# Reworked tail for the second sequence: the final transposes, squared sums, RMS normalisation and output stores interleaved with the last gate tiles

A Trainium2 kernel in raw Bass, reviewed for correctness before it was run.

## The reference

~~~python
import jax, jax.numpy as jnp
from jax import lax
import numpy as np
D_MODEL = 1024
BATCH = 1
SEQ = 512
DEPTH = 1
DEC_BATCH = 1
DEC_SEQ = 512
PAST_LEN = 128
MIX_WIDTH = D_MODEL
MLA_WIDTH = MIX_WIDTH // 2
POOL_WIDTH = MIX_WIDTH - MLA_WIDTH
N_HEADS = 8
QK_NOPE_DIM = 64
QK_ROPE_DIM = 32
QK_HEAD_DIM = QK_NOPE_DIM + QK_ROPE_DIM
V_HEAD_DIM = MLA_WIDTH // N_HEADS
Q_LORA_RANK = D_MODEL // 4
KV_LORA_RANK = D_MODEL // 8
ROPE_THETA = 10000.0
Q_BLOCK = 128
POOL_WINDOWS = (2, 4, 8, 16)
N_POOL_GROUPS = len(POOL_WINDOWS)
POOL_GROUP_DIM = POOL_WIDTH // N_POOL_GROUPS
IN_WIDTH = Q_LORA_RANK + KV_LORA_RANK + QK_ROPE_DIM + POOL_WIDTH
D_FF = 2816
CONV_WIDTH = 3
PLE_DIM = 256
EPS = 1e-6
kernel_name = 'hybrid_mla_pool_encoder'
def _rmsnorm(x, g):
    xf = x.astype(jnp.float32)
    y = xf * lax.rsqrt(jnp.mean(xf * xf, axis=-1, keepdims=True) + EPS)
    return (y * g.astype(jnp.float32)).astype(x.dtype)
def _rope_tables(seq_len, dim, dtype):
    inv = 1.0 / (ROPE_THETA ** (np.arange(0, dim, 2, dtype=np.float32) / dim))
    ang = np.arange(seq_len, dtype=np.float32)[:, None] * inv[None, :]
    emb = np.concatenate([ang, ang], axis=-1)
    return jnp.asarray(np.cos(emb), dtype), jnp.asarray(np.sin(emb), dtype)
def _rope(x, cos, sin):
    half = x.shape[-1] // 2
    rot = jnp.concatenate([-x[..., half:], x[..., :half]], axis=-1)
    return x * cos + rot * sin
def _attend(q_nope, q_rope, k_nope, k_rope, v):
    B, S, H, dn = q_nope.shape
    nb = S // Q_BLOCK
    scale = QK_HEAD_DIM ** -0.5
    def block(args):
        qn, qr = args
        s = jnp.einsum('bqhd,bkhd->bhqk', qn, k_nope) + jnp.einsum('bqhd,bkd->bhqk', qr, k_rope)
        pr = jax.nn.softmax(s.astype(jnp.float32) * scale, axis=-1).astype(v.dtype)
        return jnp.einsum('bhqk,bkhd->bqhd', pr, v)
    qn_b = q_nope.reshape(B, nb, Q_BLOCK, H, dn).transpose(1, 0, 2, 3, 4)
    qr_b = q_rope.reshape(B, nb, Q_BLOCK, H, QK_ROPE_DIM).transpose(1, 0, 2, 3, 4)
    out = lax.map(block, (qn_b, qr_b))
    return out.transpose(1, 0, 2, 3, 4).reshape(B, S, H * V_HEAD_DIM)
def _multiscale_pool(u, pool_w, pool_scale):
    B, S, C = u.shape
    uf = u.astype(jnp.float32)
    cs = jnp.concatenate([jnp.zeros((B, 1, C), jnp.float32), jnp.cumsum(uf, axis=1)], axis=1)
    t = np.arange(S)
    means = []
    for g, w in enumerate(POOL_WINDOWS):
        lo = np.clip(t - w // 2, 0, S)
        hi = np.clip(t - w // 2 + w, 0, S)
        c = cs[:, :, g * POOL_GROUP_DIM:(g + 1) * POOL_GROUP_DIM]
        cnt = jnp.asarray((hi - lo).astype(np.float32))[None, :, None]
        means.append((c[:, hi] - c[:, lo]) / cnt)
    pooled = jnp.stack(means, axis=2)
    diff = (pooled - uf.reshape(B, S, N_POOL_GROUPS, POOL_GROUP_DIM)).astype(u.dtype)
    mixed = jnp.einsum('bsgc,gcd->bsgd', diff, pool_w).reshape(B, S, C)
    return mixed * pool_scale
def _dwconv3(h, conv_w, conv_b):
    hp = jnp.pad(h, ((0, 0), (1, 1), (0, 0)))
    return hp[:, :-2] * conv_w[0] + h * conv_w[1] + hp[:, 2:] * conv_w[2] + conv_b
def _layer(x, p, norm1, w_in, q_a_norm, w_q_b, kv_a_norm, w_kv_b, pool_w, pool_scale, w_out,
           norm2, w_up, conv_w, conv_b, w_down, norm3, w_ple_gate, b_ple_gate, w_ple_proj):
    B, S, _ = x.shape
    h = _rmsnorm(x, norm1) @ w_in
    o1 = Q_LORA_RANK
    o2 = o1 + KV_LORA_RANK
    o3 = o2 + QK_ROPE_DIM
    c_q, c_kv, k_rope, u = h[..., :o1], h[..., o1:o2], h[..., o2:o3], h[..., o3:]
    q = jnp.einsum('bsr,rhd->bshd', _rmsnorm(c_q, q_a_norm), w_q_b)
    kv = jnp.einsum('bsr,rhd->bshd', _rmsnorm(c_kv, kv_a_norm), w_kv_b)
    q_nope, q_rope = q[..., :QK_NOPE_DIM], q[..., QK_NOPE_DIM:]
    k_nope, v = kv[..., :QK_NOPE_DIM], kv[..., QK_NOPE_DIM:]
    cos, sin = _rope_tables(S, QK_ROPE_DIM, x.dtype)
    q_rope = _rope(q_rope, cos[:, None, :], sin[:, None, :])
    k_rope = _rope(k_rope, cos, sin)
    attn = _attend(q_nope, q_rope, k_nope, k_rope, v)
    pool = _multiscale_pool(u, pool_w, pool_scale)
    x = x + jnp.concatenate([attn, pool], axis=-1) @ w_out
    up = _dwconv3(_rmsnorm(x, norm2) @ w_up, conv_w, conv_b)
    gate, val = up[..., :D_FF], up[..., D_FF:]
    x = x + (jax.nn.silu(gate) * val) @ w_down
    g = jax.nn.sigmoid(_rmsnorm(x, norm3) @ w_ple_gate + b_ple_gate)
    x = x + (p @ w_ple_proj) * g
    return x
def _trunk(x, p, norm1, w_in, q_a_norm, w_q_b, kv_a_norm, w_kv_b, pool_w, pool_scale, w_out,
           norm2, w_up, conv_w, conv_b, w_down, norm3, w_ple_gate, b_ple_gate, w_ple_proj, final_norm):
    for i in range(DEPTH):
        x = _layer(x, p[i], norm1[i], w_in[i], q_a_norm[i], w_q_b[i], kv_a_norm[i], w_kv_b[i],
                   pool_w[i], pool_scale[i], w_out[i], norm2[i], w_up[i], conv_w[i], conv_b[i],
                   w_down[i], norm3[i], w_ple_gate[i], b_ple_gate[i], w_ple_proj[i])
    return _rmsnorm(x, final_norm)
def setup_inputs(seed: int = 0) -> dict:
    key = jax.random.key(seed)
    ks = jax.random.split(key, 24)
    f32 = jnp.float32
    def nrm(k, shape, fan_in):
        return jax.random.normal(k, shape, f32) * (fan_in ** -0.5)
    def gain(k, shape):
        return 1.0 + 0.05 * jax.random.normal(k, shape, f32)
    L = DEPTH
    return {
        'x_prompt': jax.random.normal(ks[0], (BATCH, SEQ, D_MODEL), f32),
        'x_sample': jax.random.normal(ks[1], (DEC_BATCH, DEC_SEQ, D_MODEL), f32),
        'p_prompt': jax.random.normal(ks[2], (DEPTH, BATCH, SEQ, PLE_DIM), f32),
        'p_sample': jax.random.normal(ks[3], (DEPTH, DEC_BATCH, DEC_SEQ, PLE_DIM), f32),
        'norm1': gain(ks[4], (L, D_MODEL)),
        'w_in': nrm(ks[5], (L, D_MODEL, IN_WIDTH), D_MODEL),
        'q_a_norm': gain(ks[6], (L, Q_LORA_RANK)),
        'w_q_b': nrm(ks[7], (L, Q_LORA_RANK, N_HEADS, QK_HEAD_DIM), Q_LORA_RANK),
        'kv_a_norm': gain(ks[8], (L, KV_LORA_RANK)),
        'w_kv_b': nrm(ks[9], (L, KV_LORA_RANK, N_HEADS, QK_NOPE_DIM + V_HEAD_DIM), KV_LORA_RANK),
        'pool_w': nrm(ks[10], (L, N_POOL_GROUPS, POOL_GROUP_DIM, POOL_GROUP_DIM), POOL_GROUP_DIM),
        'pool_scale': gain(ks[11], (L, POOL_WIDTH)),
        'w_out': nrm(ks[12], (L, MIX_WIDTH, D_MODEL), MIX_WIDTH),
        'norm2': gain(ks[13], (L, D_MODEL)),
        'w_up': nrm(ks[14], (L, D_MODEL, 2 * D_FF), D_MODEL),
        'conv_w': nrm(ks[15], (L, CONV_WIDTH, 2 * D_FF), CONV_WIDTH),
        'conv_b': 0.02 * jax.random.normal(ks[16], (L, 2 * D_FF), f32),
        'w_down': nrm(ks[17], (L, D_FF, D_MODEL), D_FF),
        'norm3': gain(ks[18], (L, D_MODEL)),
        'w_ple_gate': nrm(ks[19], (L, D_MODEL, D_MODEL), D_MODEL),
        'b_ple_gate': 0.02 * jax.random.normal(ks[20], (L, D_MODEL), f32),
        'w_ple_proj': nrm(ks[21], (L, PLE_DIM, D_MODEL), PLE_DIM),
        'final_norm': gain(ks[22], (D_MODEL,)),
    }
def reference(x_prompt, x_sample, p_prompt, p_sample, norm1, w_in, q_a_norm, w_q_b, kv_a_norm, w_kv_b,
              pool_w, pool_scale, w_out, norm2, w_up, conv_w, conv_b, w_down, norm3, w_ple_gate,
              b_ple_gate, w_ple_proj, final_norm):
    y_prompt = _trunk(x_prompt, p_prompt, norm1, w_in, q_a_norm, w_q_b, kv_a_norm, w_kv_b, pool_w,
                      pool_scale, w_out, norm2, w_up, conv_w, conv_b, w_down, norm3, w_ple_gate,
                      b_ple_gate, w_ple_proj, final_norm)
    y_sample = _trunk(x_sample, p_sample, norm1, w_in, q_a_norm, w_q_b, kv_a_norm, w_kv_b, pool_w,
                      pool_scale, w_out, norm2, w_up, conv_w, conv_b, w_down, norm3, w_ple_gate,
                      b_ple_gate, w_ple_proj, final_norm)
    return (y_prompt, y_sample)
_drawn_inputs = setup_inputs
def setup_inputs(seed=0):
    import zlib
    import numpy as np
    out = dict(_drawn_inputs(seed))
    spreads = {}
    factors = {'q_a_norm': 8.0,
     'kv_a_norm': 8.0,
     'conv_b': 18.047,
     'norm3': 200.0,
     'b_ple_gate': 200.0,
     'pool_scale': 8.0,
     'norm2': 6.879,
     'p_prompt': 2.794,
     'p_sample': 2.796,
     'w_ple_gate': 3.976,
     'w_ple_proj': 2.785}
    for name, (base, spread) in spreads.items():
        noise = np.random.default_rng([zlib.crc32(name.encode()), seed]).standard_normal(out[name].shape)
        drawn = base * np.exp(spread * noise) if base else spread * noise
        out[name] = __import__('jax').numpy.asarray(drawn.astype(out[name].dtype))
    for name, factor in factors.items():
        out[name] = (out[name] * factor).astype(out[name].dtype)
    return out
~~~

## The kernel before

This version passed the check below.

Parts that the change does not touch are left out, as marked.

~~~python
from contextlib import ExitStack
import numpy as np
import concourse.bass as bass
from concourse import mybir
F32 = mybir.dt.float32
F32R = mybir.dt.float32r
ACT = mybir.ActivationFunctionType
ALU = mybir.AluOpType
AX_X = mybir.AxisListType.X
P = 128
D = 1024
S = 512
NSEQ = 2
KT = D // P
TT = S // P
Q_RANK, KV_RANK, ROPE, NOPE, V_DIM, HEADS = 256, 128, 32, 64, 64, 8
HEAD = NOPE + ROPE
POOL_WINDOWS = (2, 4, 8, 16)
PAD = 8
UB = S + 2 * PAD
FF = 2816
FT = FF // P
NPAIR = FT // 2
EPS = 1e-6
LINE = 16
N1 = 4 * 2 * FT
N2, N3, GQ = N1 + KT, N1 + 2 * KT, N1 + 3 * KT
GKV, PSC, BG = GQ + 2, GQ + 3, GQ + 7
NPAR = BG + KT
T_IN, T_POOL, T_ATT, T_OUT = 0, 6, 9, 17
POOL_TILE = {3: 2, 2: 3, 1: 4, 0: 7}
MIX_BANK = (6, 7, 4, 5, 6, 7, 6, 7)
T_UP = T_OUT + NSEQ * KT
T_DN = T_UP
NU = 7 * NPAIR
T_GATE = T_DN + NU
DN_G = (0, None, 2, None, None, 1, None)
DN_S = (None, 1, None, 2, 0, None, 3)
DN_W = ((0, 0), None, (1, 0), None, None, None, (1, 1))
DN_T = (None, 3, None, 1, 0, 2, None)
DN_FRESH = (0, 1, 4)
DN_ADD = ((1, 4), (1, 0), (0, 4), (0, 4), (0, 0), (1, 4))
# ... lines 43 to 46 left out
ACT_TURNED = (1, 3, 5, 7, 9)
ACT_SQUARES = 5
BANK = {"1": 0, "2": 0, "6": 1, "7": 1, "4": 1, "5": 2, "3": 2}
FRESH = ("1", "6", "5")
STEADY = ("1", "6", "5", "2", "7", "3", "4")
UP_SLOT = {"1": 0, "6": 1, "5": 2, "2": 3, "7": 0, "3": 1, "4": 2}
UP_COUNT = {"2": 1, "1": 2, "6": 3, "5": 4, "7": 5, "3": 6, "4": 7}
ENTRY = ("1", "5", "6", "2", "7", "3", "4")
PIECE = {"1": 0, "2": 4, "b": 8, "3": 12, "5": 16, "6": 20, "7": 24, "4": 28}
WHOLE_DONE = (1, 2, 4, 8)
def encoder(nc, x, p_in, w, y, consts):
    with ExitStack() as ctx:
        def sb(name, shape, dt=F32):
            return ctx.enter_context(nc.sbuf_tensor(name, shape, dt))
        def sem(name):
            return ctx.enter_context(nc.semaphore(name))
        par = sb("par", [P, LINE * -(-NPAR // LINE)])
        XT = sb("XT", [P, NSEQ * KT * S])
        XH = sb("XH", [P, NSEQ, KT, S], F32R)
        XL = sb("XL", [P, NSEQ, KT, S], F32R)
        XS = (1, 0)
        xt = XT[:, :].rearrange("p (s k t) -> p s k t", s=NSEQ, k=KT)
        R = sb("R", [P, NSEQ, S])
        ident = sb("ident", [P, P])
        ones = sb("ones", [P, P])
        WR = sb("WR", [P, 2, KT, P])
        WH = sb("WH", [P, 2, KT, P], F32R)
        WL = sb("WL", [P, 2, KT, P], F32R)
        diag = sb("diag", [P, TT, P])
        edge = sb("edge", [P, 4, 2 * PAD])
        V_COL, R_COL, SSX, NB, FS, FV, FR, HALF, CP = 0, 40, 80, 88, 100, 116, 124, 132, 140
        RS, RC = FS, FV
        col = sb("col", [P, LINE * -(-(CP + 32) // LINE)])
        SF = sb("SF", [P, LINE * -(-5124 // LINE)])
        with ExitStack() as tail:
            TL = tail.enter_context(nc.sbuf_tensor("TL", [P, 14 * D], F32))
        GHL = sb("GHL", [P, 2, 2, NSEQ, S], F32R)
        WDHL = sb("WDHL", [P, 2, 2, D], F32R)
        CHL = sb("CHL", [P, 2, 3, NSEQ, S], F32R)
        RB = sb("RB", [P, S])
        xtok = [v.rearrange("p (a d) -> p a d", a=TT) for v in (SF[:, 0:TT * D], TL[:, 0:TT * D])]
        prow = XT[:, 4096 - 512:4096].rearrange("p (a d) -> p a d", a=4)
        SQ = SF[:, 0:1024].rearrange("p (s t) -> p s t", s=NSEQ)
        SQT = SF[:, 1024:1536]
# ... lines 91 to 94 left out
        PD = XT[:, 0:4096].rearrange("p (s g t) -> p s g t", s=NSEQ, g=4)
        cs = XT[:, 4096:7168].rearrange("p (c s t) -> p c s t", c=3, s=NSEQ)
        PT = XT[:, :].rearrange("p (a k q) -> p a k q", a=4, k=TT)
        PB = [SF[:, 0:512], SF[:, 512:1024], SF[:, 4608:5120]]
        VB = [v.rearrange("p (k d) -> p k d", d=P) for v in (SF[:, 3072:4096], SF[:, 1536:2560])]
        QF = R
        QTMP = SQT
        DR = [SF[:, 2560:3072], diag[:, :, :].rearrange("p t q -> p (t q)")]
        QH, QL = GHL[:, 0], GHL[:, 1]
        KH = WDHL[:, 0].rearrange("p s (h t) -> p s h t", h=2)
        KL = WDHL[:, 1].rearrange("p s (h t) -> p s h t", h=2)
        AR = TL[:, 12 * D:14 * D].rearrange("p (a t) -> p a t", a=4)
        M1C = TL[:, 4 * D:6 * D].rearrange("p (a t) -> p a t", a=4)
        SB = XT[:, 0:4 * S].rearrange("p (a t) -> p a t", a=4)
        TB = XT[:, 4 * S:8 * S].rearrange("p (a t) -> p a t", a=4)
        SG = SF[:, 0:2048].rearrange("p (f s t) -> p f s t", f=2, s=NSEQ)
        CV = SF[:, 2048:3072].rearrange("p (s t) -> p s t", s=NSEQ)
        M5C = SF[:, 3072:4096].rearrange("p (f t) -> p f t", f=2)
        E1 = SF[:, 4096:5120].rearrange("p (f t) -> p f t", f=2)
        RAW = [WR, TL[:, 12 * D:14 * D].rearrange("p (a k m) -> p a k m", a=2, k=KT)]
# ... lines 115 to 133 left out
        flat_w = WDHL[:, :, :, :].rearrange("p a c t -> p a (c t)").rearrange("p a (k t) -> p a k t", k=4)
        MOVE = {"1": (XH[:, 0, 0:4], XL[:, 0, 0:4]), "2": (XH[:, 0, 4:8], XL[:, 0, 4:8]),
                "5": (XH[:, 1, 0:4], XL[:, 1, 0:4]), "3": (XH[:, 1, 4:8], XL[:, 1, 4:8]),
                "b": (flat_c[:, 0], flat_c[:, 1]),
                "6": (flat_g[:, 0], flat_g[:, 1]), "7": (flat_w[:, 0], flat_w[:, 1]), "4": (flat_c[:, 0], flat_c[:, 1])}
        RAWE = TL[:, 0:2 * D].rearrange("p (a k m) -> p a k m", a=2, k=KT)
        EWH, EWL = (WDHL[:, a].rearrange("p v (k m) -> p v k m", k=KT) for a in range(2))
        PTS = TL[:, 10 * D:12 * D].rearrange("p (a t) -> p a t", a=4)
        PTR = SF[:, 2048:4096].rearrange("p (a t) -> p a t", a=4)
        GH, GL = flat_g[:, 0], flat_g[:, 1]
        sq3 = [SF[:, 2052:2564], SF[:, 2564:3076]]
        ptok = TL[:, 8 * D:10 * D].rearrange("p (s t d) -> p s t d", s=NSEQ, t=TT)
        PLR = SF[:, 3076:3588].rearrange("p (a k m) -> p a k m", a=2, k=2)
        GZ = SF[:, 3588:4612].rearrange("p (a t) -> p a t", a=2)
        GS = [SF[:, 4612:5124], SF[:, 1540:2052]]
        PLH = WDHL[:, 0].rearrange("p k (a m) -> p a k m", m=P)
        PLL = WDHL[:, 1].rearrange("p k (a m) -> p a k m", m=P)
        PH, PL = (CHL[:, :, :, :, :].rearrange("p a c s t -> p (a c s t)")[:, b * D:(b + 2) * D].rearrange("p (k s t) -> p k s t", k=2, s=NSEQ)
                  for b in (0, 2))
        gain_row = TL[:, 0:D]
        OT = TL[:, D:4 * D].rearrange("p (a d) -> p a d", a=3)
        ps = [ctx.enter_context(nc.psum_tensor(f"ps{b}", [P, 512], F32)) for b in range(8)]
        xt_dram = nc.dram_tensor("xt_scratch", (P, NSEQ * KT * S), F32, kind="Internal").ap()
        pt_dram = nc.dram_tensor("pt_scratch", (P, 4 * S), F32, kind="Internal").ap()
        g_dram = nc.dram_tensor("g_scratch", (P, 3 * NPAIR * S), F32, kind="Internal").ap().rearrange("p (j c) -> p j c", j=3)
        s_dram = nc.dram_tensor("s_scratch", (P, NPAIR * 4 * S), F32, kind="Internal").ap()
        t_dram = nc.dram_tensor("t_scratch", (P, NPAIR * 4 * S), F32, kind="Internal").ap()
        ident_in, norm1_in, gains_in, taps_in, tabs_in, edge_in, row_in = (sem(n) for n in (
            "ident_in", "norm1_in", "gains_in", "taps_in", "tabs_in", "edge_in", "row_in"))
        lane_in = [sem(f"lane_in{i}") for i in range(2 * TT)]
        x_in, wd_in, g_in = lane_in, lane_in[:4], lane_in[4:]
        win_in = [sem(f"win_in{i}") for i in range(2)]
        ring_in = [sem(f"ring_in{i}") for i in range(2)]
        poolw_in, wq_in, wkv_in = sem("poolw_in"), sem("wq_in"), sem("wkv_in")
        ple_in = [sem(f"ple_in{i}") for i in range(2)]
        p_in_sem = sem("p_tokens_in")
        g_out = [sem(f"g_out{i}") for i in range(2)]
        s_sum, s_out, t_in, t_sum, t_out = (sem(n) for n in ("s_sum", "s_out", "t_in", "t_sum", "t_out"))
        xt_spilled = [sem(f"xt_spilled{i}") for i in range(2)]
        xt_back = [sem(f"xt_back{i}") for i in range(4)]
        out_done = [sem(f"out_done{i}") for i in range(3)]
        w_hi, w_lo, rot_done = sem("w_hi"), sem("w_lo"), sem("rot_done")
        consts_set, par_tr, par_copied = sem("consts_set"), sem("par_tr"), sem("par_copied")
# ... lines 177 to 201 left out
        tap1, tap0, conv_done, silu_done, g_ready = (sem(n) for n in (
            "tap1", "tap0", "conv_done", "silu_done", "g_ready"))
        cp_ready = sem("cp_ready")
        g_hi, g_lo, dn_tile, dn_ready, dn_free = (sem(n) for n in ("g_hi", "g_lo", "dn_tile", "dn_ready", "dn_free"))
        x3_sq, p_tr_ready, p_hi, p_lo = (sem(n) for n in ("x3_sq", "p_tr_ready", "p_hi", "p_lo"))
        pl_hi, pl_lo = sem("pl_hi"), sem("pl_lo")
        gate_ready, ple_ready, gz_ready, sig_ready, gp_ready, x4_ready = (sem(n) for n in (
            "gate_ready", "ple_ready", "gz_ready", "sig_ready", "gp_ready", "x4_ready"))
        f_tr, f_sq, f_sum, f_v, f_r, f_out = (sem(n) for n in ("f_tr", "f_sq", "f_sum", "f_v", "f_r", "f_out"))
        block = ctx.enter_context(nc.Block())
        def slot(n):
            return (n if n < T_GATE else n + 1) % 2
        def d_slot(n):
            return (n + 3) % 4
        def unit_done(n):
            p, k = divmod(n, NPAIR)
            return (dn_ready, 4 * p + 4) if k == NPAIR - 1 else (dn_tile, n - p + 1)
        def x_bank(u):
            return ps[(4, 5, 6, 2, 3)[u % 5]]
        def f_bank(g):
            return ps[[2, 3, 6, 7, 2, 3, 6, 7, 2, 3, 6, 7, 0, 1, 4, 5][g]]
        def mm3(pe, out, wh, wl, xh, xl, first, last, skip=False):
            pe.matmul(out, wh, xh, start=first, stop=False, skip_group_check=skip)
            pe.matmul(out, wh, xl, start=False, stop=False, skip_group_check=skip)
            return pe.matmul(out, wl, xh, start=False, stop=last, skip_group_check=skip)
        def p_buf(v):
            return PB[v % 3]
        def s_bank(v):
            return ps[(2, 3, 1)[v % 3]]
        def kv_place(i):
            return (slot(T_ATT), 5) if i == 0 else (slot(T_ATT + 1), 0)
        def split_kv_hi(act, i, free, count):
            a, b = kv_place(i)
            act.wait_ge(free, count)
            act.activation(WH[:, a, b:b + 2, :].rearrange("p c (h d) -> p h c d", h=2),
                           WR[:, a, b:b + 2, :].rearrange("p h (c d) -> p h c d", c=2), ACT.Copy).then_inc(w_hi, 1)
        def split_kv_lo(dve, i, count):
            a, b = kv_place(i)
            dve.wait_ge(w_hi, count + 1)
            for c in range(2):
                hi, lo = (v[:, a, b + c, :].rearrange("p (h d) -> p h d", h=2) for v in (WH, WL))
                ins = dve.tensor_tensor(lo, WR[:, a, b:b + 2, c * NOPE:(c + 1) * NOPE], hi.bitcast(F32), ALU.subtract)
            ins.then_inc(w_lo, 1)
        def split_w_hi(act, n, free, count, cols=KT, base=0):
            if free is not None:
                act.wait_ge(free, count)
            act.activation(WH[:, slot(n), base:cols, :], WR[:, slot(n), base:cols, :], ACT.Copy).then_inc(w_hi, 1)
        def split_w_lo(dve, n, count, cols=KT, base=0):
            dve.wait_ge(w_hi, count + 1)
            dve.tensor_tensor(WL[:, slot(n), base:cols, :], WR[:, slot(n), base:cols, :],
                              WH[:, slot(n), base:cols, :].bitcast(F32), ALU.subtract).then_inc(w_lo, 1)
        def diff_pair(q):
            g, s = 3 - q // 2, q % 2
# ... lines 255 to 298 left out
        def _(sp):
            sp.dma_start(ident[:, :], consts["ident"]).then_inc(ident_in, 16)
            cols_in = [320, 256, 416 + 3 * P, 416 + 2 * P, 416 + P, 0, None, 128, 416]
            def load_x(s, q):
                cols = slice(q * 2 * P, (q + 1) * 2 * P)
                sp.dma_start(xtok[s][:, :, cols], x[s].rearrange("(t p) d -> p t d", p=P)[:, :, cols]).then_inc(x_in[s * TT + q], 16)
            def first_in(n):
                sp.dma_start(WR[:, n, :, :], wtile(w["w_in"][:, cols_in[n]:cols_in[n] + P])).then_inc(win_in[n], 16)
# ... lines 307 to 477 left out
            for n in range(4, NU):
# ... lines 479 to 499 left out
                if n == 8:
                    sp.wait_ge(conv_done, 4 * FT)
                    sp.wait_ge(pt_out, 16)
                    sp.dma_start(SF[:, 2048:4096], pt_dram).then_inc(p_in_sem, 16)
            def store(s):
                for t in range(TT):
                    g = s * TT + t
                    sp.wait_ge(f_out, 2 * (g + 1))
                    sp.dma_start(y[s][t * P:(t + 1) * P, :], OT[:, g % 3, :]).then_inc(out_done[g % 3], 16)
            def gate_load(k):
                m, n = k % KT, T_GATE + k
                sp.wait_ge(w_lo, n - 1 if k else n - 2)
                sp.dma_start(WR[:, slot(n), :, :], wtile(w["w_ple_gate"][:, m * P:(m + 1) * P])).then_inc(ring_in[slot(n)], 16)
            def ple_load(k):
                m = k % KT
                if k >= 2:
                    sp.wait_ge(pl_lo, k - 1)
                else:
                    sp.wait_ge(p_lo, 4)
                sp.dma_start(PLR[:, k % 2], wtile(w["w_ple_proj"][:, m * P:(m + 1) * P])).then_inc(ple_in[k % 2], 16)
            for k in range(NSEQ * KT):
                gate_load(k)
                ple_load(k)
                if k == KT:
                    sp.wait_ge(dn_ready, 28)
                    sp.dma_start(gain_row, w["final_norm"].partition_broadcast(P)).then_inc(row_in, 16)
                if k == NSEQ * KT - 3:
                    store(0)
            store(1)
            for a in range(3):
                sp.wait_ge(out_done[a], 16 * ((NSEQ * TT + 2 - a) // 3))
        @block.tensor
        def _(pe):
            def x_unit(u):
                s, f = divmod(u, KT)
                pe.wait_ge(x_in[s * TT + f // 2], 16)
                if u >= 5:
                    pe.wait_ge(x_split, u - 4)
                b = x_bank(u)
                for t in range(TT):
                    ins = pe.transpose(b[:, t * P:(t + 1) * P], xtok[s][:, t, f * P:(f + 1) * P], ident[:, :])
                ins.then_inc(x_tr, 1)
            def in_tile(a, s, kts=range(KT), fresh=False):
                n = a + (a >= T_POOL)
                for k in kts:
                    if fresh:
                        pe.wait_ge(x_split, s * KT + k + 1)
                    ins = mm3(pe, ps[2 * (a % 2) + s][:, :], WH[:, slot(n), k, :], WL[:, slot(n), k, :],
                              XH[:, s, k, :], XL[:, s, k, :], k == 0, k == KT - 1)
                    if k == KT - 1:
                        ins.then_inc(acc_ready, 1)
            def mix(q):
# ... lines 552 to 573 left out
            pe.wait_ge(norm1_in, 16)
            pe.transpose(ps[7][:, 0:KT], prow[0:KT, 3, :], ident[0:KT, 0:KT]).then_inc(par_tr, 1)
            def unread(count):
                for _ in range(count):
# ... lines 578 to 588 left out
            rest = NPAR - N2
            pe.transpose(ps[7][:, 256:256 + rest], prow[0:rest, 2, :], ident[0:rest, 0:rest]).then_inc(par_tr, 1)
            pe.wait_ge(w_lo, 1)
            for k in range(KT):
# ... lines 593 to 912 left out
            for n in range(NU - 3, NU):
                down(n)
            def gate(k):
                s, m = divmod(k, KT)
                n, c = T_GATE + k, k % 2
                pe.wait_ge(w_lo, n + 1)
                if k >= 2:
                    pe.wait_ge(gz_ready, k - 1)
                else:
                    pe.wait_ge(dn_free, 16 + c + 1)
# ... lines 923 to 929 left out
                if k >= 2:
                    pe.wait_ge(gp_ready, k - 1)
                else:
                    pe.wait_ge(dn_free, 20 + c + 1)
# ... lines 934 to 936 left out
                ins.then_inc(ple_ready, 1)
            def turn_x4(s, tiles=range(TT)):
                for t in tiles:
                    for h in range(2):
                        g = (s * TT + t) * 2 + h
                        if 4 <= g < 12:
                            pe.wait_ge(f_out, g - 3)
                        for f in range(4):
                            ins = pe.transpose(f_bank(g)[:, f * P:(f + 1) * P],
                                               xt[:, XS[s], 4 * h + f, t * P:(t + 1) * P], ident[:, :])
                        ins.then_inc(f_tr, 1)
            pe.wait_ge(p_lo, 4)
            gate(0)
            spread(B_X3, 7)
            for k in range(1, KT):
                gate(k)
            pe.wait_ge(v_ready, 7)
            pe.wait_ge(sq_sum, 15 + 2 * KT)
            pe.wait_ge(dn_free, 24)
            sums(2, 1).then_inc(ss_ready, 1)
            gate(KT)
            pe.wait_ge(r_copied, 3)
            spread(B_X3 + 1, 3)
            gate(KT + 1)
            pe.wait_ge(r_copied, 4)
            pe.wait_ge(x4_ready, KT)
            turn_x4(0, [0, 1])
            gate(KT + 2)
            gate(KT + 3)
            turn_x4(0, [2, 3])
            for k in range(KT + 4, 2 * KT):
                gate(k)
            pe.wait_ge(x4_ready, 2 * KT)
            turn_x4(1)
        @block.scalar
        def _(act):
            act.dma_start(prow[0:KT, 3, :], w["norm1"].rearrange("(k p) -> k p", p=P)).then_inc(norm1_in, 16)
            small = [("norm2", 8), ("norm3", 8), ("q_a_norm", 2), ("kv_a_norm", 1), ("pool_scale", 4),
                     ("b_ple_gate", 8)]
            r = 0
            for name, k in small:
                act.dma_start(prow[r:r + k, 2, :], w[name].rearrange("(k p) -> k p", p=P)).then_inc(gains_in, 16)
                r += k
            taps = [w["conv_w"][k] for k in range(3)] + [w["conv_b"]]
            for k in range(4):
                h = (k % 2) * 44
                act.dma_start(prow[h:h + 44, k // 2, :], taps[k].rearrange("(k p) -> k p", p=P)).then_inc(taps_in, 16)
            def x_unit(u):
                s, f = divmod(u, KT)
                act.wait_ge(x_tr, u + 1)
                if u in ACT_TURNED:
                    act.activation(xt[:, XS[s], f, :], x_bank(u)[:, :], ACT.Copy)
                act.activation(XH[:, s, f, :], x_bank(u)[:, :], ACT.Copy, scale=par[:, N1 + f:N1 + f + 1]).then_inc(x_hi, 1)
            def squares(rows):
                for row in rows:
                    s, t = divmod(row, TT)
# ... lines 993 to 995 left out
                    act.activation(SF[:, 4096:5120], xtok[s][:, t, :], ACT.Square,
                                   accum_out=col[:, SSX + s * TT + t:SSX + s * TT + t + 1]).then_inc(x_sq, 1)
            act.wait_ge(consts_set, 1)
            act.activation(SF[:, 4096:4097], ones[:, 0:1], ACT.Copy)
# ... lines 1000 to 1010 left out
            def copy_r(q, bank):
                act.wait_ge(rb_ready, q + 1)
                act.activation(R[:, q % 2, :], ps[bank][:, :], ACT.Copy).then_inc(r_copied, 1)
            def c_split(c, s):
                act.activation(CHL[:, 0, c, s, :], cs[:, c, s, :], ACT.Copy).then_inc(c_hi, 1)
            def diff_hi(q):
                g, s = 3 - q // 2, q % 2
                act.wait_ge(diff_ready[s], 4 - g)
                if q == 6:
                    act.wait_ge(acc_ready, 16)
                act.activation(diff_pair(q)[0], PD[:, s, g, :], ACT.Copy).then_inc(d_hi, 1)
            def mix_out(q):
                g, s = 3 - q // 2, q % 2
                act.wait_ge(mix_ready, q + 1)
                act.activation(PD[:, s, g, :] if g else XH[:, s, 4, :], ps[MIX_BANK[q]][:, :], ACT.Copy,
                               scale=par[:, PSC + g:PSC + g + 1]).then_inc(mix_hi, 1)
            def keep(q):
                g, s = 3 - q // 2, q % 2
                act.wait_ge(mix_hi, q + 1)
                act.activation(XH[:, s, 4 + g, :], PD[:, s, g, :], ACT.Copy).then_inc(keep_hi, 1)
            def load_hi(n, free, count):
                act.wait_ge(win_in[slot(n)], 16 * (n // 2 + 1 - (n > T_POOL and n % 2 == 0)))
# ... lines 1033 to 1036 left out
            for s in range(NSEQ):
                act.wait_ge(kr_ready, s + 1)
                for h in range(2):
                    act.activation(KH[NOPE:HEAD, s, h, :], SQ[NOPE:HEAD, s, :], ACT.Copy).then_inc(kr_hi, 1)
            load_hi(3, acc_ready, 4)
            load_hi(4, acc_ready, 6)
# ... lines 1043 to 1375 left out
            def m1_copy(m):
                act.wait_ge(dn_ready, m + 1)
                act.activation(M1C[:, m, :], ps[m][:, :], ACT.Copy).then_inc(m_copied, 1)
            def x3_hi_of(j):
                s, m = X3[j]
                act.wait_ge(dn_free, X3_ADDED[j])
                act.activation(XH[:, s, m, :], xt[:, XS[s], m, :], ACT.Copy,
                               scale=par[:, N3 + m:N3 + m + 1]).then_inc(b_hi, 1)
                if j >= 2:
                    act.wait_ge(sq_sum, 15 + j - 1)
                else:
                    act.wait_ge(p_lo, 4)
                act.activation(sq3[j % 2], xt[:, XS[s], m, :], ACT.Square).then_inc(x3_sq, 1)
            def p_high(s):
                act.wait_ge(p_in_sem, 48)
                for k in range(2):
                    act.activation(PH[:, k, s, :], PTR[:, 2 * s + k, :], ACT.Copy).then_inc(p_hi, 1)
            def gate_hi(k, free, count):
                n = T_GATE + k
# ... lines 1395 to 1413 left out
            def ple_hi(k, free, count):
                act.wait_ge(ple_in[k % 2], 16 * (k // 2 + 1))
                act.wait_ge(free, count)
                act.activation(PLH[:, k % 2], PLR[:, k % 2], ACT.Copy).then_inc(pl_hi, 1)
            def gate(k):
                m = k % KT
                if k + 2 < 2 * KT:
                    gate_hi(k + 2, gate_ready, k + 1)
                act.wait_ge(gz_ready, k + 1)
                if k >= 2:
                    act.wait_ge(x4_ready, k - 1)
                act.activation(GS[k % 2], GZ[:, k % 2, :], ACT.Sigmoid, bias=par[:, BG + m:BG + m + 1]).then_inc(sig_ready, 1)
                if k + 2 < 2 * KT:
                    ple_hi(k + 2, ple_ready, k + 1)
            def finish(tiles):
                for t in tiles:
                    for h in range(2):
                        g = 2 * t + h
                        act.wait_ge(f_tr, g + 1)
                        if g >= 2:
                            act.wait_ge(f_sq, g - 1)
                        act.activation(SQ[:, h, :], f_bank(g)[:, :], ACT.Square,
                                       accum_out=col[:, FS + g:FS + g + 1]).then_inc(f_sq, 1)
            for k in range(2):
                ple_hi(k, m_summed, 6 * NPAIR + 4)
            copy_r(B_X3, 7)
            for k in range(KT):
                if k < 4:
                    x3_hi_of(12 + k)
                gate(k)
            copy_r(B_X3 + 1, 3)
            gate(KT)
            gate(KT + 1)
            finish([0, 1])
            gate(KT + 2)
            gate(KT + 3)
            finish([2, 3])
            for k in range(KT + 4, 2 * KT):
                gate(k)
            finish(range(TT, 2 * TT))
        @block.vector
        def _(dve):
            def f32(v):
                return v.bitcast(F32)
            dve.memset(ones[:, :], 1.0).then_inc(consts_set, 1)
            dve.memset(col[:, HALF:HALF + 8], -0.5).then_inc(consts_set, 1)
            dve.wait_ge(par_tr, 1)
            dve.tensor_copy(par[:, N1:N2], ps[7][:, 0:KT]).then_inc(par_copied, 1)
            dve.wait_ge(par_copied, 1)
            def x_turned(u):
                s, f = divmod(u, KT)
                dve.wait_ge(x_hi, u + 1)
                dve.tensor_copy(xt[:, XS[s], f, :], x_bank(u)[:, :])
            def x_low(u):
                s, f = divmod(u, KT)
                dve.wait_ge(x_hi, u + 1)
                dve.scalar_tensor_tensor(XL[:, s, f, :], x_bank(u)[:, :], par[:, N1 + f:N1 + f + 1],
                                         f32(XH[:, s, f, :]), ALU.mult, ALU.subtract).then_inc(x_split, 1)
            for u in range(3):
                if u not in ACT_TURNED:
                    x_turned(u)
# ... lines 1475 to 1487 left out
            split_w_lo(dve, 1, 1)
            def mean(out, total, n, done=None):
                dve.tensor_scalar(out, total, 1.0 / n, EPS, ALU.mult, ALU.add).then_inc(done, 1)
            def diagonal(q, cols):
                dve.wait_ge(col_ready, cols)
                if q:
                    dve.wait_ge(rb_ready, q)
# ... lines 1495 to 1497 left out
            for row in range(ACT_SQUARES, NSEQ * TT):
# ... lines 1499 to 1502 left out
                dve.tensor_tensor_reduce(R[:, :, :].rearrange("p s t -> p (s t)"), xtok[s][:, t, :], xtok[s][:, t, :], 1.0, 0.0,
                                         ALU.mult, ALU.add, col[:, SSX + row:SSX + row + 1]).then_inc(x_split, 1)
            dve.wait_ge(x_split, NSEQ * KT + NSEQ * TT - ACT_SQUARES)
            dve.wait_ge(x_sq, ACT_SQUARES)
# ... lines 1507 to 1515 left out
            def times_r(n, s, out):
                dve.wait_ge(r_copied, s + 1)
                dve.wait_ge(acc_ready, 2 * n + s + 1)
                return dve.tensor_tensor(out, ps[2 * (n % 2) + s][:, :], R[:, s, :], ALU.mult).then_inc(acc_free, 1)
            def mix_low(q):
                s = q % 2
                dve.wait_ge(mix_hi, q + 1)
                dve.scalar_tensor_tensor(XL[:, s, 4, :], ps[MIX_BANK[q]][:, :], par[:, PSC:PSC + 1],
                                         f32(XH[:, s, 4, :]), ALU.mult, ALU.subtract).then_inc(mix_lo, 1)
            def latent(a, c, s):
                times_r(a, s, cs[:, c, s, :])
# ... lines 1527 to 1531 left out
            def apply(c, s, gain, bank):
                dve.scalar_tensor_tensor(cs[:, c, s, :], cs[:, c, s, :], par[:, gain:gain + 1], ps[bank][:, :],
                                         ALU.mult, ALU.mult).then_inc(c_applied, 1)
            def latent_low(c, s, count):
                dve.wait_ge(c_hi, count)
                dve.tensor_tensor(CHL[:, 1, c, s, :], cs[:, c, s, :], f32(CHL[:, 0, c, s, :]), ALU.subtract).then_inc(c_lo, 1)
            chained = 0
            for n in range(1):
                if n == 0:
                    for s in range(NSEQ):
# ... lines 1542 to 1544 left out
                        if s:
                            dve.wait_ge(kr_ready, s)
                        dve.tensor_tensor(SQT[NOPE:HEAD, :], kr[HEAD:P, :], tab_k[HEAD:P, :], ALU.mult).then_inc(kr_step, 1)
                        dve.tensor_tensor(SQ[NOPE:HEAD, s, :], kr[NOPE:HEAD, :], tab_k[NOPE:HEAD, :], ALU.mult).then_inc(kr_step, 1)
                        dve.wait_ge(kr_step, 2 * s + 2)
# ... lines 1550 to 1959 left out
            def add_down(j):
# ... lines 1961 to 1970 left out
                dve.tensor_tensor(xt[:, XS[s], base + m, :], xt[:, XS[s], base + m, :], ps[4 * (1 - g % 2) + m][:, :],
                                  ALU.add).then_inc(dn_free, 1)
            def x3_low(j):
                s, m = X3[j]
                dve.wait_ge(b_hi, 32 + j + 1)
                dve.scalar_tensor_tensor(XL[:, s, m, :], xt[:, XS[s], m, :], par[:, N3 + m:N3 + m + 1], f32(XH[:, s, m, :]),
                                         ALU.mult, ALU.subtract).then_inc(b_lo, 1)
            def p_low(s):
                for k in range(2):
# ... lines 1980 to 2000 left out
            def ple_low(k):
                dve.wait_ge(pl_hi, k + 1)
                dve.tensor_tensor(PLL[:, k % 2], PLR[:, k % 2], f32(PLH[:, k % 2]), ALU.subtract).then_inc(pl_lo, 1)
            def gate(k):
                s, m = divmod(k, KT)
                c = k % 2
                dve.wait_ge(gate_ready, k + 1)
                if k >= 2:
                    dve.wait_ge(sig_ready, k - 1)
                dve.tensor_tensor(GZ[:, c, :], ps[4 + c][:, :], R[:, s, :], ALU.mult).then_inc(gz_ready, 1)
                if k + 2 < 2 * KT:
                    split_w_lo(dve, T_GATE + k + 2, T_GATE + k + 2)
                dve.wait_ge(ple_ready, k + 1)
                dve.wait_ge(sig_ready, k + 1)
                dve.tensor_tensor(GS[c], ps[c][:, :], GS[c], ALU.mult).then_inc(gp_ready, 1)
                dve.wait_ge(gp_ready, k + 1)
                dve.tensor_tensor(xt[:, XS[s], m, :], xt[:, XS[s], m, :], GS[c], ALU.add).then_inc(x4_ready, 1)
                if k + 2 < 2 * KT:
                    ple_low(k + 2)
            def finish(tiles):
                def stats(t):
                    dve.wait_ge(f_sq, 2 * t + 2)
                    dve.tensor_tensor(col[:, FV + t:FV + t + 1], col[:, FS + 2 * t:FS + 2 * t + 1],
                                      col[:, FS + 2 * t + 1:FS + 2 * t + 2], ALU.add).then_inc(f_sum, 1)
                    dve.wait_ge(f_sum, t + 1)
                    mean(col[:, FV + t:FV + t + 1], col[:, FV + t:FV + t + 1], D, f_v)
                stats(tiles[0])
                for t in tiles:
                    if t + 1 in tiles:
                        stats(t + 1)
                    dve.wait_ge(f_r, t + 1)
                    if t >= 3:
                        dve.wait_ge(out_done[t % 3], 16 * (t // 3))
                    for h in range(2):
                        cols = slice(h * S, (h + 1) * S)
                        dve.scalar_tensor_tensor(OT[:, t % 3, cols], f_bank(2 * t + h)[:, :],
                                                 col[:, FR + t:FR + t + 1], gain_row[:, cols], ALU.mult, ALU.mult).then_inc(f_out, 1)
            def norm3(s):
                dve.wait_ge(ss_ready, 6 + s)
                mean(col[:, V_COL + 32 + 4 * s:V_COL + 36 + 4 * s], ps[2 if s else 6][:, 4 * s:4 * s + 4], D, v_ready)
                diagonal(B_X3 + s, 7 + s)
            norm3(0)
            for k in range(2):
                ple_low(k)
            split_w_lo(dve, T_GATE + 1, T_GATE + 1)
            for m in range(4):
                add_down(20 + m)
            dve.wait_ge(r_copied, 3)
            for k in range(KT):
                if k < 4:
                    x3_low(12 + k)
                gate(k)
            norm3(1)
            dve.wait_ge(r_copied, 4)
            gate(KT)
            gate(KT + 1)
            dve.wait_ge(row_in, 16)
            finish([0, 1])
            gate(KT + 2)
            gate(KT + 3)
            finish([2, 3])
            for k in range(KT + 4, 2 * KT):
                gate(k)
            finish(range(TT, 2 * TT))
        @block.gpsimd
        def _(pool):
            def rot_columns(n, k):
                q = ROPE // 2
                pool.tensor_scalar(WR[:, slot(n), 0:k, HEAD:HEAD + q], WR[:, slot(n), 0:k, HEAD - q:HEAD], -1.0, 1.0,
                                   ALU.mult, ALU.mult).then_inc(rot_done, 1)
                pool.tensor_copy(WR[:, slot(n), 0:k, HEAD + q:P], WR[:, slot(n), 0:k, NOPE:NOPE + q]).then_inc(rot_done, 1)
            def root(q, n, count):
                pool.wait_ge(v_ready, count)
                pool.tensor_tensor(col[:, R_COL + 4 * q:R_COL + 4 * q + n], col[:, V_COL + 4 * q:V_COL + 4 * q + n],
                                   col[:, HALF:HALF + n], ALU.pow).then_inc(col_ready, 1)
            pool.wait_ge(win_in[0], 16)
            rot_columns(T_IN, KT)
            pool.wait_ge(consts_set, 2)
            root(B_X, 8, 1)
            pool.wait_ge(kr_done, 4)
            for s in range(NSEQ):
                pool.wait_ge(acc_free, 2 + s + 1)
                pool.tensor_tensor(SQ[:, s, :], cs[:, 2, s, :], cs[:, 2, s, :], ALU.mult).then_inc(sq_ready, 1)
            def diff_low(q):
                g, s = 3 - q // 2, q % 2
# ... lines 2086 to 2092 left out
            def add_turned(n):
                pool.wait_ge(q_step, n + 1)
                pool.wait_ge(qf_ready, n + 1)
                pool.tensor_tensor(QF[NOPE:HEAD, n % 2, :], QF[NOPE:HEAD, n % 2, :], QTMP[NOPE:HEAD, :],
                                   ALU.add).then_inc(q_rot, 1)
            root(B_KV, 8, 2)
            pool.wait_ge(xt_spilled[0], 16)
# ... lines 2100 to 2106 left out
            for s in range(NSEQ):
                pool.wait_ge(acc_free, 10 + s + 1)
                pool.tensor_tensor(SQ[:, s, :], cs[:, 0, s, :], cs[:, 0, s, :], ALU.mult).then_inc(sq_part, 1)
            pool.wait_ge(wq_in, 32)
            rot_columns(T_ATT, 4)
            for s in range(NSEQ):
                pool.wait_ge(acc_free, 12 + s + 1)
                if s:
                    pool.wait_ge(sq_ready, 3)
                pool.tensor_tensor(SQT, cs[:, 1, s, :], cs[:, 1, s, :], ALU.mult).then_inc(sq_part, 1)
                pool.wait_ge(sq_part, s + 3)
                pool.tensor_tensor(SQ[:, s, :], SQ[:, s, :], SQT, ALU.add).then_inc(sq_ready, 1)
            root(B_Q, 4, 3)
            root(B_Q + 1, 4, 4)
# ... lines 2121 to 2286 left out
_WEIGHTS = ["norm1", "w_in", "q_a_norm", "w_q_b", "kv_a_norm", "w_kv_b", "pool_w", "pool_scale", "w_out", "norm2",
# ... lines 2288 to 2300 left out
def kernel(**inputs):
# ... lines 2302 to 2305 left out
    def dram(name, a):
        a = np.ascontiguousarray(a)
        arrays[f"in_{name}"] = a
        return nc.dram_tensor(f"in_{name}", a.shape, mybir.dt.from_np(a.dtype), kind="ExternalInput").ap()
# ... lines 2310 to 2313 left out
    y = [nc.dram_tensor(f"out_{i}", (S, D), F32, kind="ExternalOutput").ap() for i in range(NSEQ)]
# ... lines 2315 to 2318 left out
~~~

## The change

The final norm of the second sequence used to start only after all sixteen gate tiles were done. The new code transposes its first four feature tiles before the last gate and three more while that gate finishes, leaving only the eighth tile to transpose afterwards. The squared sums are taken in three parts. The first half is multiplied by the gain early into `GX`, and ScalarE scales it at the end while VectorE normalises the second half. Outputs go to `OTE`, laid over the finished first-sequence residual, so no store has to drain before the next tile is written.

~~~diff
--- before.py
+++ after.py
@@ -151,8 +151,10 @@
         PH, PL = (CHL[:, :, :, :, :].rearrange("p a c s t -> p (a c s t)")[:, b * D:(b + 2) * D].rearrange("p (k s t) -> p k s t", k=2, s=NSEQ)
                   for b in (0, 2))
         gain_row = TL[:, 0:D]
         OT = TL[:, D:4 * D].rearrange("p (a d) -> p a d", a=3)
+        OTE = XT[:, 4096:8192].rearrange("p (a d) -> p a d", a=4)
+        GX = TL[:, 12 * D:14 * D].rearrange("p (a t) -> p a t", a=4)
         ps = [ctx.enter_context(nc.psum_tensor(f"ps{b}", [P, 512], F32)) for b in range(8)]
         xt_dram = nc.dram_tensor("xt_scratch", (P, NSEQ * KT * S), F32, kind="Internal").ap()
         pt_dram = nc.dram_tensor("pt_scratch", (P, 4 * S), F32, kind="Internal").ap()
         g_dram = nc.dram_tensor("g_scratch", (P, 3 * NPAIR * S), F32, kind="Internal").ap().rearrange("p (j c) -> p j c", j=3)
@@ -219,8 +221,10 @@
         def x_bank(u):
             return ps[(4, 5, 6, 2, 3)[u % 5]]
         def f_bank(g):
             return ps[[2, 3, 6, 7, 2, 3, 6, 7, 2, 3, 6, 7, 0, 1, 4, 5][g]]
+        def late_bank(t, h):
+            return ps[((2, 3, 6, 7), (4, 0, 5, 1))[h][t]]
         def mm3(pe, out, wh, wl, xh, xl, first, last, skip=False):
             pe.matmul(out, wh, xh, start=first, stop=False, skip_group_check=skip)
             pe.matmul(out, wh, xl, start=False, stop=False, skip_group_check=skip)
             return pe.matmul(out, wl, xh, start=False, stop=last, skip_group_check=skip)
@@ -524,11 +528,19 @@
                     sp.wait_ge(dn_ready, 28)
                     sp.dma_start(gain_row, w["final_norm"].partition_broadcast(P)).then_inc(row_in, 16)
                 if k == NSEQ * KT - 3:
                     store(0)
-            store(1)
+            for t in range(TT):
+                g = TT + t
+                rows = slice(t * P, (t + 1) * P)
+                sp.wait_ge(sig_ready, NSEQ * KT + t + 1)
+                if t == TT - 1:
+                    sp.dma_start(y[1][rows, 0:S], OTE[:, t, 0:S]).then_inc(out_done[g % 3], 16)
+                sp.wait_ge(f_out, 2 * TT + t + 1)
+                first = S if t == TT - 1 else 0
+                sp.dma_start(y[1][rows, first:D], OTE[:, t, first:D]).then_inc(out_done[g % 3], 16)
             for a in range(3):
-                sp.wait_ge(out_done[a], 16 * ((NSEQ * TT + 2 - a) // 3))
+                sp.wait_ge(out_done[a], 16 * (3, 4, 2)[a])
         @block.tensor
         def _(pe):
             def x_unit(u):
                 s, f = divmod(u, KT)
@@ -963,12 +975,31 @@
             turn_x4(0, [0, 1])
             gate(KT + 2)
             gate(KT + 3)
             turn_x4(0, [2, 3])
-            for k in range(KT + 4, 2 * KT):
+            def turn_late(t, h, fs):
+                for f in fs:
+                    ins = pe.transpose(late_bank(t, h)[:, f * P:(f + 1) * P],
+                                       xt[:, XS[1], 4 * h + f, t * P:(t + 1) * P], ident[:, :])
+                ins.then_inc(f_tr, 1)
+            for k in range(KT + 4, 2 * KT - 1):
                 gate(k)
+            pe.wait_ge(x4_ready, KT + 4)
+            pe.wait_ge(f_out, 2 * TT)
+            for t in range(TT):
+                turn_late(t, 0, range(4))
+            gate(2 * KT - 1)
+            pe.wait_ge(x4_ready, 2 * KT - 1)
+            for t in range(TT):
+                if t == 2:
+                    pe.wait_ge(gz_ready, 2 * KT)
+                if t == 3:
+                    pe.wait_ge(gp_ready, 2 * KT)
+                turn_late(t, 1, range(3))
             pe.wait_ge(x4_ready, 2 * KT)
-            turn_x4(1)
+            for t in range(TT):
+                pe.wait_ge(f_sq, 3 * TT + t + 1)
+                turn_late(t, 1, range(3, 4))
         @block.scalar
         def _(act):
             act.dma_start(prow[0:KT, 3, :], w["norm1"].rearrange("(k p) -> k p", p=P)).then_inc(norm1_in, 16)
             small = [("norm2", 8), ("norm3", 8), ("q_a_norm", 2), ("kv_a_norm", 1), ("pool_scale", 4),
@@ -1447,11 +1478,24 @@
             finish([0, 1])
             gate(KT + 2)
             gate(KT + 3)
             finish([2, 3])
-            for k in range(KT + 4, 2 * KT):
+            for k in range(KT + 4, 2 * KT - 1):
                 gate(k)
-            finish(range(TT, 2 * TT))
+            def late_square(n, t, h, cols, out):
+                act.wait_ge(f_tr, n + 1)
+                act.wait_ge(f_sq, n - 1)
+                act.activation(SQ[:, n % 2, cols], late_bank(t, h)[:, cols], ACT.Square, accum_out=col[:, out:out + 1]).then_inc(f_sq, 1)
+            for t in range(TT):
+                late_square(2 * TT + t, t, 0, slice(0, S), FS + 2 * TT + 2 * t)
+            gate(2 * KT - 1)
+            for t in range(TT):
+                late_square(3 * TT + t, t, 1, slice(0, 3 * P), FS + 2 * TT + 2 * t + 1)
+            for t in range(TT):
+                late_square(4 * TT + t, t, 1, slice(3 * P, S), SSX + t)
+            for t in range(TT):
+                act.wait_ge(f_r, TT + t + 1)
+                act.activation(OTE[:, t, 0:S], GX[:, t, :], ACT.Copy, scale=col[:, FR + TT + t:FR + TT + t + 1]).then_inc(sig_ready, 1)
         @block.vector
         def _(dve):
             def f32(v):
                 return v.bitcast(F32)
@@ -2058,11 +2102,33 @@
             finish([0, 1])
             gate(KT + 2)
             gate(KT + 3)
             finish([2, 3])
-            for k in range(KT + 4, 2 * KT):
+            for k in range(KT + 4, 2 * KT - 1):
                 gate(k)
-            finish(range(TT, 2 * TT))
+            for t in range(TT):
+                dve.wait_ge(f_sq, 2 * TT + t + 1)
+                dve.tensor_tensor(GX[:, t, :], late_bank(t, 0)[:, :], gain_row[:, 0:S], ALU.mult)
+            gate(2 * KT - 1)
+            for t in range(TT):
+                c = FV + TT + t
+                dve.wait_ge(f_sq, 3 * TT + t + 1)
+                dve.tensor_tensor(col[:, c:c + 1], col[:, FS + 2 * (TT + t):FS + 2 * (TT + t) + 1],
+                                  col[:, FS + 2 * (TT + t) + 1:FS + 2 * (TT + t) + 2], ALU.add).then_inc(f_sum, 1)
+            def late_stats(t):
+                c = FV + TT + t
+                dve.wait_ge(f_sum, TT + t + 1)
+                dve.wait_ge(f_sq, 4 * TT + t + 1)
+                dve.tensor_tensor(col[:, c:c + 1], col[:, c:c + 1], col[:, SSX + t:SSX + t + 1], ALU.add).then_inc(f_sum, 1)
+                dve.wait_ge(f_sum, 2 * TT + t + 1)
+                mean(col[:, c:c + 1], col[:, c:c + 1], D, f_v)
+            late_stats(0)
+            for t in range(TT):
+                if t + 1 < TT:
+                    late_stats(t + 1)
+                dve.wait_ge(f_r, TT + t + 1)
+                dve.scalar_tensor_tensor(OTE[:, t, S:D], late_bank(t, 1)[:, :], col[:, FR + TT + t:FR + TT + t + 1],
+                                         gain_row[:, S:D], ALU.mult, ALU.mult).then_inc(f_out, 1)
         @block.gpsimd
         def _(pool):
             def rot_columns(n, k):
                 q = ROPE // 2
~~~

## The check

The check is the build for the chip, then a run in the instruction-level simulator with its race detector on. The run must end, and the outputs must be finite and agree with the reference within bounds. The ways it can end:

A. it passes
B. a data race: two accesses to the same memory (SBUF, PSUM or DRAM) that nothing orders, a PSUM bank conflict among them
C. a semaphore race: a wait that different increments can meet, or an increment or clear that is not ordered with a wait and can change what the wait sees
D. deadlock or hang: instructions wait on each other for ever, whether the build finds the cycle, the simulator stops, or the run times out
E. NaN or inf turns up in an output or on the way
F. wrong values: finite, but they differ from the reference by more than the check allows
G. a read of memory that was never written or still holds another tile's data, or an access out of bounds
H. the build refuses the kernel: no space, an operand or instruction that the hardware rules do not allow, or a check of the builder such as low-precision accumulation
I. the chip stops the program with an error

## The review, before the run

**SBUF overlays (least trusted).** `TL` is freed at once, so `GHL`, `WDHL` and `CHL` lie on it: 4096 + 4096 + 6144 = 14336 words = 14·D.
- `GX = TL[:, 12 * D:14 * D]` is therefore the last 2·D of `CHL`. The gates read `PH` and `PL` at `CHL` 0:4·D. `PLH`/`PLL` lie in `WDHL`, and `gain_row`/`OT` lie in `TL` 0:4·D. None of these meets `GX`.
- Older users of that range (`RAW[1]`, `AR`, a moving operand) belong to earlier phases. Their last uses are partly unseen, but the down and gate chains come between.
- `OTE = XT[:, 4096:8192]` is `xt[:, XS[0]]`, because `XS = (1, 0)`. Its last readers are the first eight transpose groups, `f_tr` ≤ 8. ACT writes it after `f_tr` 20, and DVE after `f_sq` 17 or more, which implies `f_tr` 17.
- The second sequence's residual is in `XT` 0:4096 and is untouched.

**PSUM banks.**
- `late_bank(t, 0)` is 2, 3, 6, 7. Their earlier readers are closed by `pe.wait_ge(f_out, 2 * TT)`. That covers ACT too, since each output follows `f_r`, `f_v` and `f_sq`.
- `late_bank(t, 1)` is 4, 0, 5, 1. Gate 14 used 4 and 0, closed by `x4_ready` 15. Gate 15 uses 5 and 1, closed by `gz_ready` 16 before t = 2 and `gp_ready` 16 before t = 3.
- The eighth tile is transposed into a bank only after `f_sq` 13 + t, when ACT has finished its first 384 columns. DVE reads that bank after `f_sq` 17 + t.
- `GX` reads bank `(t, 0)` after `f_sq` 9 + t, so ACT and DVE never meet there.
- A later transpose may clear write bits but leaves the data, as in the existing four-transposes-per-bank pattern (Trainium skill, "PSUM — Partial Sum Buffer").

**Counts.**
- `f_tr`: 8, then 9–12, 13–16, 17–20. `late_square` waits n + 1 for n = 8..19.
- `f_sq`: same numbering. The n − 1 wait frees `SQ[:, n % 2]`.
- `f_sum`: 4, then 5–8, then 9–12. Waits are 5 + t and 9 + t. Only DVE increments it.
- `f_v`: still one increment per tile, so the unchanged Pool side should see its usual eight.
- `sig_ready`: 16 from the gates, then 17–20, matching SP's `NSEQ * KT + t + 1`.
- `f_out`: 8, then 9–12, matching `2 * TT + t + 1`.
- `out_done[0]`: g = 0, 3, 6 gives 3. `out_done[1]`: g = 1, 4 and 7 twice gives 4. `out_done[2]`: g = 2, 5 gives 2. The wait `(3, 4, 2)[a]` is the full total, so stores in flight together cannot meet it early. DVE's remaining wait, 16 on `out_done[0]`, precedes the stores of g = 3 and 6.

**Deadlock.**
- The early transposes need `x4_ready` 12 and `f_out` 8, both made before DVE's gate 12.
- ACT's first squares follow its gate 14; DVE's `GX` products wait only on those.
- PE then issues gate 15, needing `gz_ready` and `gp_ready` 14 from DVE gate 13.
- DVE and ACT gate 15 follow, releasing PE's waits for 16.
- The last transposes wait only on ACT squares whose `f_tr` has already been given. ACT's closing copies come after all its squares, so `late_stats` is not held behind them.

**Same-engine order.** `GX` writes carry no increment. ACT reads them after `f_r`, which follows `f_v` from a later DVE instruction. The passing kernel uses the same pattern, for example in `split_kv_lo`. DVE's in-place additions have `f_sum` waits, and `mean` follows one.

**Data and numerics.** Tiles 0–3 are gates 8–11, tiles 4–6 are gates 12–14, and tile 7 is gate 15; the waits 12, 15 and 16 match. The sum is 512 + 384 + 128 = 1024 columns. Columns `FS`+8..15, `FV`+4..7 and `FR`+4..7 fit, and `SSX`+0..3 is dead since the first norm. Each half gets x · gain · r once. All slices are initialised.

**Operands.** ACT `Copy` with a column scale, PSUM squares with `accum_out`, and one PSUM input per DVE instruction all have precedents here.

The residual doubt is an unseen user of `GX`'s bytes or of `SSX`.

A 0.88, B 0.05, C 0.02, D 0.02, E 0.005, F 0.015, G 0.005, H 0.005, I 0.00

Forecast: A

## The result

The version passed the check. It also gave the right result on a Trainium2 chip.

## An earlier try

An earlier version of this change deadlocked:

~~~text
DeadlockException: Deadlock detected!
simulate(): machine quiescent with 19 timeline(s) still parked — deadlock:
  core 0 I-5178: parked on DeviceAcquire { device: Engine { engine: PE, component: WAIT_STAGE }, role: OTHER, parts: DeviceParts { mask: 65535, mode: 0 } }
  core 0 I-5178: parked on SemWait { wait: SyncWait { sync_type: semaphore, id: 251, ant_name: Some("f_sq"), wait_mode: sem_ge_imm, wait_value: Some(17), wait_reg: None }, receive_overhead_ns: 29 }
  core 0 I-5180: parked on DeviceAcquire { device: Engine { engine: PE, component: WAIT_STAGE }, role: OTHER, parts: DeviceParts { mask: 65535, mode: 0 } }
  core 0 I-5182: parked on DeviceAcquire { device: Engine { engine: PE, component: WAIT_STAGE }, role: OTHER, parts: DeviceParts { mask: 65535, mode: 0 } }
  core 0 I-5184: parked on DeviceAcquire { device: Engine { engine: PE, component: WAIT_STAGE }, role: OTHER, parts: DeviceParts { mask: 65535, mode: 0 } }
  core 0 I-7050: parked on SemWait { wait: SyncWait { sync_type: semaphore, id: 250, ant_name: Some("f_tr"), wait_mode: sem_ge_imm, wait_value: Some(17), wait_reg: None }, receive_overhead_ns: 4 }
[cut]
~~~

From that version to this one:

~~~diff
--- before.py
+++ after.py
@@ -991,19 +991,19 @@
             pe.wait_ge(x4_ready, 2 * KT - 1)
             for t in range(TT):
                 if t == 2:
                     pe.wait_ge(gz_ready, 2 * KT)
                 if t == 3:
                     pe.wait_ge(gp_ready, 2 * KT)
                 turn_late(t, 1, range(3))
             pe.wait_ge(x4_ready, 2 * KT)
             for t in range(TT):
-                pe.wait_ge(f_sq, 4 * TT + t + 1)
+                pe.wait_ge(f_sq, 3 * TT + t + 1)
                 turn_late(t, 1, range(3, 4))
         @block.scalar
         def _(act):
             act.dma_start(prow[0:KT, 3, :], w["norm1"].rearrange("(k p) -> k p", p=P)).then_inc(norm1_in, 16)
             small = [("norm2", 8), ("norm3", 8), ("q_a_norm", 2), ("kv_a_norm", 1), ("pool_scale", 4),
                      ("b_ple_gate", 8)]
             r = 0
             for name, k in small:
                 act.dma_start(prow[r:r + k, 2, :], w[name].rearrange("(k p) -> k p", p=P)).then_inc(gains_in, 16)
~~~

## Which parts matter

Each of these was run through the same check:

- the change without its part at lines 528 to 530 (from `store(1)`) of the kernel before: deadlocked ("DeadlockException: Deadlock detected! / simulate(): machine quiescent with 5 timeline(s) still parked — deadlock: /   core 0 I-753: parked on SemWait { wait: SyncWait { sync_type: semaphore, id: 255, ant_name: Some("f_out"), wait_mode: sem_ge_imm, wait_value: Some(14), wait_reg: None }, receive_overhead_ns: 0 }")
- the change without its part at lines 967 to 970 (from `for k in range(KT + 4, 2 * KT):`) of the kernel before: deadlocked ("DeadlockException: Deadlock detected! / simulate(): machine quiescent with 13 timeline(s) still parked — deadlock: /   core 0 I-5144: parked on SemWait { wait: SyncWait { sync_type: semaphore, id: 249, ant_name: Some("x4_ready"), wait_mode: sem_ge_imm, wait_value: Some(16), wait_reg: None }, receive_overhead_ns: 12 }")
- the change without its part at lines 2062 to 2064 (from `for k in range(KT + 4, 2 * KT):`) of the kernel before: failed with a data race ("RaceCondition: Single-core race (core 0) / READ(col) without proper synchronization with prior op WRITE(col) which is Activation instruction #906, but this READ is only synchronized with Activation instructions through #905. / Prior Instruction I-7039 : ACT Activation wait:S[f_sq]>=11 out=[dt.float32@SF_set:[[5136, 128], [1, 384]], dt.float32@col_set+109:[[176, 128], [1, 1]]] in=[dt.float32@ps4_set:[[512, 128], [1, 384]], 0, 1, 0] func=ActivationFunctionType.Square  update:S[f_sq]++1")

## Why

**The last transposes on TensorE.** The final loop waits with `pe.wait_ge(f_sq, 3 * TT + t + 1)`, which is 13 + t. The first sequence gives eight `f_sq` counts, the first halves give 9 to 12, and the 384-column squares give 13 to 16. The wait is met exactly when ScalarE has finished `slice(0, 3 * P)` of the bank that the eighth tile is about to enter.

The earlier try shows how small the slip can be. It waited for `4 * TT + t + 1`, which is 17 for the first trip. Count 17 comes from `late_square(4 * TT + t, ...)`, whose first line waits for `f_tr` 17. That `f_tr` comes from `turn_late(t, 1, range(3, 4))`, placed after the TensorE wait. TensorE waited for a square that waited for the transpose behind TensorE's own wait. The log names both ends: `f_sq` at 17 and `f_tr` at 17.

A wait with too low a number would let TensorE write a bank while ScalarE reads it. That was not run.

**TensorE before gate 15.** ScalarE places four squares before `gate(2 * KT - 1)`, and VectorE places the `GX` products there. They need `f_tr` 9 to 12. TensorE gives these after `x4_ready` 12 and `f_out` 8, before its own gate 15.

With the old TensorE tail the run deadlocked on `x4_ready` 16. TensorE asked for it ahead of every transpose of the second sequence. By the code, ScalarE stood at `f_tr` 9, ahead of the gate 15 sigmoid that the sixteenth residual tile needs.

**The statistics on VectorE.** A tile's sum now has three parts: columns `FS` + 8 + 2t, `FS` + 9 + 2t and `SSX` + t, over 512, 384 and 128 features. The first addition waits for `f_sq` 13 + t and the second for 17 + t.

With the old VectorE tail, `stats(4)` waited for `f_sq` 10. That count now marks a first half of another token tile. The tool reported the unordered read against the write of `col` + 109, which is `FS` + 9, written by the square with n = 12 and its wait of 11. So the counts kept their name but changed their meaning.

**The stores.** VectorE now increments `f_out` once per tile of the second sequence, so the total is 12. The new waits are 9 to 12, and `sig_ready` 17 to 20 covers the halves that ScalarE writes. With the old SP tail, `store(1)` asked for 10, 12, 14 and 16, and the run parked at 14. These stores take `OT`, which no longer holds these rows; by the code, the ones behind 10 and 12 had already been issued.

The last tile makes two stores on `out_done[1]`, so the closing total is four. The old total of three could have been met with one transfer unfinished; this was not run by itself.

**Banks and overlays.** The second halves use banks 4, 0, 5 and 1. `x4_ready` 15 closes the first two, `gz_ready` 16 the third and `gp_ready` 16 the fourth. `OTE` lies over the first sequence's residual, whose last transposes are `f_tr` 8. ScalarE writes `OTE` after `f_tr` 20, and VectorE after `f_sq` 17 or more. `GX` starts where the `PH` and `PL` views end. Removing one of these waits was not run.

**Not settled.** The ScalarE part was not left out on its own. The Pool code that turns `f_v` into `f_r` is not printed; the pass shows only that it still fits. No timing is shown, so nothing here says the new order is faster.

## On a chip

The version also gave the right result on a Trainium2 chip, so the chip question is answered for that result, though it does not show that every timing is safe. The Trainium skill's page "PSUM — Partial Sum Buffer" says that the chip does not arbitrate when two engines meet in one bank and quadrant, so the bank waits traced in the code still carry that weight.

## The review in hindsight

The forecast was right. The deciding step was the line "The last transposes wait only on ACT squares whose `f_tr` has already been given", backed by the count 13 + t. The earlier try differs from this version in exactly that number, and it deadlocked.

The totals were also worked out from the code: twelve for `f_out`, twenty for `sig_ready` and four for `out_done[1]`. The run with the old SP tail parked at `f_out` 14, which agrees with a total of twelve. The `f_sq` numbering agrees with the reported race, where the square that writes `FS` + 9 carries a wait of 11.

The "least trusted" label went to the `SBUF` overlays. The failures shown were all in the semaphore waits and their order: two missing parts and the earlier try deadlocked, and one missing part raced. The pass agrees with the overlay check, but no run disturbed an overlay; the failing runs show only that the semaphore chains, the `f_sq` one between TensorE and ScalarE among them, break easily. The review rested the `f_v` to `f_r` step on "the unchanged Pool side", which is not printed.

## What to carry to other kernels

When a change splits one unit of work into parts on a shared counter, number every increment again and then recheck every waiter on that counter. The same kernel with one engine's old tail left in deadlocked for SP and TensorE and raced for VectorE. When two engines alternate over a bank, take each wait's number, find the instruction that makes it, and check that this instruction does not need something placed after the wait. Here 17 in place of 13 closed a ring.
